# A change to a kernel

A Trainium2 kernel in raw Bass. Each change is traced through the code before it is run; then its result is given, and at the end why.

## The inputs

From the reference program:

~~~python
D_MODEL = 1024
BATCH = 1
SEQ = 512
DEPTH = 2
DEC_BATCH = 8
DEC_SEQ = 1
PAST_LEN = 2048
PAGE_SIZE = 128
N_EVEN = (DEPTH + 1) // 2
N_ODD = DEPTH // 2
D_FF = ((8 * D_MODEL // 3 + 127) // 128) * 128
RMS_EPS = 1e-6
ROPE_THETA = 10000.0
CHUNK = 128
Q_BLOCK = 128
RET_HEADS = 4
RET_DK = D_MODEL // 8
RET_DV = D_MODEL // 4
SSM_HEADS = 16
SSM_HEAD_DIM = 64
SSM_D_INNER = SSM_HEADS * SSM_HEAD_DIM
SSM_STATE = 64
SSM_GROUPS = 2
CONV_W = 4
CONV_DIM = SSM_D_INNER + 2 * SSM_GROUPS * SSM_STATE
HYB_IN = 2 * RET_HEADS * RET_DK + 2 * RET_HEADS * RET_DV + SSM_D_INNER + CONV_DIM + SSM_HEADS
HYB_MIX = RET_HEADS * RET_DV + SSM_D_INNER
MLA_HEADS = 16
Q_LORA = 512
KV_LORA = 256
QK_NOPE = 64
QK_ROPE = 32
V_DIM = 64
MLA_IN = Q_LORA + KV_LORA + QK_ROPE
MLA_SCALE = (QK_NOPE + QK_ROPE) ** -0.5
kernel_name = 'hybrid_retention_ssd_mla_macaron_step'
~~~

The reference program's inputs, by name, type and shape:

~~~text
x_prompt: float32 [1, 512, 1024]
x_sample: float32 [8, 1, 1024]
state_ret: float32 [1, 8, 4, 128, 256]
state_ssm: float32 [1, 8, 16, 64, 64]
state_conv: float32 [1, 8, 3, 1280]
cache_ckv: float32 [1, 160, 128, 256]
cache_krope: float32 [1, 160, 128, 32]
page_table: int32 [8, 16]
norm_ffn1: float32 [2, 1024]
ffn1_w_in: float32 [2, 1024, 5632]
ffn1_w_out: float32 [2, 2816, 1024]
norm_mix: float32 [2, 1024]
norm_ffn2: float32 [2, 1024]
ffn2_w_in: float32 [2, 1024, 5632]
ffn2_w_out: float32 [2, 2816, 1024]
hyb_w_in: float32 [1, 1024, 5392]
hyb_w_out: float32 [1, 2048, 1024]
hyb_conv_w: float32 [1, 4, 1280]
hyb_conv_b: float32 [1, 1280]
hyb_dt_bias: float32 [1, 16]
hyb_a_log: float32 [1, 16]
hyb_d_skip: float32 [1, 16]
hyb_norm_w: float32 [1, 1024]
mla_w_in: float32 [1, 1024, 800]
mla_q_norm_w: float32 [1, 512]
mla_kv_norm_w: float32 [1, 256]
mla_w_uq: float32 [1, 512, 1536]
mla_w_uk: float32 [1, 256, 16, 64]
mla_w_uv: float32 [1, 256, 16, 64]
mla_w_o: float32 [1, 1024, 1024]
final_norm_w: float32 [1024]
~~~

## The kernel

This version passes the check below. Parts that the changes do not touch are left out, as marked.

~~~python
import numpy as np
import concourse.bass as bass
from concourse import mybir
from contextlib import ExitStack
F32 = mybir.dt.float32
F32R = mybir.dt.float32r
I32 = mybir.dt.int32
ALU = mybir.AluOpType
ACT = mybir.ActivationFunctionType
AX = mybir.AxisListType
P = 128
D = 1024
KD = D // P
NP_ = 512
NS = 8
T = NP_ + NS
TH = T // 2
TQ = T // 4
NTT = NP_ // P
FF = 2816
KF = FF // P
# ... lines 22 to 25 left out
RH, RDK, RDV = 4, 128, 256
SH, SHD = 16, 64
CONV_W = 4
XBC = 10
MH, NOPE, ROPE, VD = 16, 64, 32, 64
QL, KVL = 512, 256
MLA_SCALE = (NOPE + ROPE) ** -0.5
NEG = -1e30
R = 4
CW = 4 * P
# ... lines 36 to 41 stand in the diff
V_COLS = 180
NORM_COL = [V_FFN1[0], V_MIX[0], V_FFN2[0], V_FFN1[1], V_MIX[1], V_FFN2[1], V_FINAL]
class Shared:
    pass
class Plan:
    def __init__(self):
        self.n, self.turns = 0, [0, 0]
        self.set_of, self.turn_of = {}, {}
        self.first, self.count = {}, {}
        self.chunks = []
        self.order = []
    def step(self, name, chunks=0, unused=0):
        s = self.n % 2
        self.set_of[name], self.turn_of[name] = s, self.turns[s]
        self.turns[s] += 1
        self.n += 1
        self.first[name], self.count[name] = len(self.chunks), chunks + unused
        for c in range(chunks):
            self.chunks.append((name, c == chunks - 1, True))
        for c in range(unused):
            self.chunks.append((name, False, False))
        self.order.append(name)
# ... lines 64 to 73 stand in the diff
        if ph in FFNS:
            ffn_steps(plan, ph)
        elif ph == "hyb":
            hyb_steps(plan)
        else:
            mla_steps(plan)
    plan.step("final stats")
    while len(plan.chunks) % R:
        plan.chunks.append(("pad", False, False))
    for _ in range(R):
        plan.chunks.append(("pad", False, False))
    return plan
STORES = {"hyb": 4, "mla": 2}
FFNS = ("a0", "b0", "a1", "b1")
PHASES = ("a0", "hyb", "b0", "a1", "mla", "b1")
# ... lines 89 to 96 left out
    for g, after in enumerate(("ssm xT0", "ssm xT1", "ssm prep")):
# ... lines 98 to 165 left out
def program(nc, io, phases=PHASES):
    plan = make_plan(phases)
    NCH = len(plan.chunks)
    BASE = SCRATCH + 128
    cursor = [BASE]
    def at(name, shape, offset, dtype=F32):
        return nc.alloc_sbuf_tensor_at(name, shape, dtype, offset=offset)
    def sb(name, shape, dtype=F32):
# ... lines 174 to 176 left out
    XT, _ = sb("residual", [P, KD, T])
    XHR, XH_OFF = sb("x_high", [P, KD, ROW], F32R)
    XLR, XL_OFF = sb("x_low", [P, KD, ROW], F32R)
    XH, XL = XHR[:, :, 0:T], XLR[:, :, 0:T]
    WRAW, _ = sb("w_raw", [P, R, CW])
    WH, WH_OFF = sb("w_high", [P, R, CW], F32R)
    WL, _ = sb("w_low", [P, R, CW], F32R)
    RSTD, RSTD_OFF = sb("rstd", [P, T])
    SQS, SQS_OFF = sb("square_sums", [P, T])
    cursor[0] += 4 * T
    SQT, SQT_OFF = sb("squares", [P, 2, T])
    VT, VT_OFF = sb("variance", [P, 4, TQ])
    GU, GU_OFF = sb("gate_up", [P, 2, 2, T])
    SGT, SG_OFF = sb("silu_gate", [P, 2, T])
    HT, HT_OFF = sb("hidden", [P, 2, T])
    PV, _ = sb("vectors", [P, V_COLS])
    CON, _ = sb("constants", [P, 5, P])
    REGION = cursor[0]
# ... lines 195 to 202 stand in the diff
    sem = lambda name: stack.enter_context(nc.semaphore(name))
    w_loaded = [sem(f"w_loaded{i}") for i in range(R)]
    w_high = sem("w_high_done")
    w_split = sem("w_split_done")
    w_used = sem("w_used")
    acc_full = [sem(f"acc_full{i}") for i in range(2)]
    acc_free = [sem(f"acc_free{i}") for i in range(2)]
# ... lines 210 to 214 left out
    xh_done, xl_done = sem("x_high_done"), sem("x_low_done")
    stats_full, spread_full = sem("norm_sums_full"), sem("rstd_spread")
    rcp_done, root_done, rstd_done = sem("rcp_done"), sem("root_done"), sem("rstd_done")
    silu_done, hid_done = sem("silu_done"), sem("hidden_done")
    hh_done, hl_done = sem("hidden_high_done"), sem("hidden_low_done")
    dve_seq, act_seq, pool_seq = sem("dve_seq"), sem("act_seq"), sem("pool_seq")
# ... lines 221 to 226 stand in the diff
        return PS[:, bank0(step):bank0(step) + banks, 0:TH]
    def halves(ap):
        return ap.rearrange("p (b t) -> p b t", b=2)
    def wait_full(eng, step, i=None):
        n = plan.turn_of[step] + 1
        eng.wait_ge(acc_full[plan.set_of[step]], n if i is None else n + i)
    def wait_free(eng, step, i=None):
        n = plan.turn_of[step] + 1
        eng.wait_ge(acc_free[plan.set_of[step]], n if i is None else n + i)
    def acquire(pe, step, i=None):
        n = plan.turn_of[step]
        if n:
            pe.wait_ge(acc_free[plan.set_of[step]], n if i is None else n + i)
    nn_of = {}
    for n, ph in enumerate(phases):
        nn_of[ph] = n
    NN = len(phases)
    norm_col = [NORM_COL[PHASES.index(ph)] for ph in phases] + [V_FINAL]
    ffn_index = {f: n for n, f in enumerate(ph for ph in phases if ph in FFNS)}
    def wait_stored(eng, f):
        n = nn_of[f]
        if n and phases[n - 1] in STORES:
            eng.wait_ge(out_stored, 16 * sum(STORES[ph] for ph in phases[:n] if ph in STORES))
    def slot_free(eng, n, i=None, used=0, split=0):
        if n < R:
            return
        step, last, real = plan.chunks[n - R]
        if not real:
            eng.wait_ge(w_split, n - R + 1 if i is None else split * i + (n - R + 1))
        elif last:
            wait_full(eng, step, i)
        else:
            k = plan.used_through(n - R)
            eng.wait_ge(w_used, k if i is None else used * i + k)
    def split_high(act, n, i=None, used=0, split=0, per_slot=0):
        slot = n % R
        k = 16 * (n // R + 1)
        act.wait_ge(w_loaded[slot], k if i is None else 16 * per_slot * i + k)
        slot_free(act, n, i, used, split)
        nc.scalar.activation(WH[:, slot, :], WRAW[:, slot, :], ACT.Copy).then_inc(w_high, 1)
    def split_low(dve, n, i=None, per=0):
        slot = n % R
        dve.wait_ge(w_high, n + 1 if i is None else per * i + (n + 1))
        nc.vector.tensor_tensor(WL[:, slot, :], WRAW[:, slot, :], WH[:, slot, :].bitcast(F32),
                                ALU.subtract).then_inc(w_split, 1)
    def gemm(pe, step, mtiles, ktiles, rhs, i=None, split=0, before_k=None, cols=TH):
        acquire(pe, step, i)
        first, b0 = plan.first[step], bank0(step)
        blocks = [(k, m) for k in range(ktiles) for m in range(mtiles)]
        for c in range((len(blocks) + 3) // 4):
            n = first + c
            slot = n % R
            for j, (k, m) in enumerate(blocks[4 * c:4 * c + 4]):
                if before_k and m == 0:
                    before_k(k)
                if j == 0:
                    pe.wait_ge(w_split, n + 1 if i is None else split * i + (n + 1))
                wh, wl = (w[:, slot, j * P:(j + 1) * P] for w in (WH, WL))
                xh, xl = rhs(k)
                for w, x, start, stop in ((wh, xh, k == 0, False), (wh, xl, False, False),
                                          (wl, xh, False, k == ktiles - 1)):
                    for half in range(2):
                        mm = nc.tensor.matmul(PS[:, b0 + 2 * m + half, 0:cols], w,
                                              x[:, half * cols:(half + 1) * cols], start=start, stop=stop)
            if 4 * c + 4 >= len(blocks):
# ... lines 292 to 297 stand in the diff
        terms = [SQS[:]]
        if nn == 0:
            terms = [SQ0[:, t, :] for t in range(KD)]
            pe.wait_ge(c_loaded, 16)
        if nn == NN:
            terms += [SQT[:, 0, :], SQT[:, 1, :]]
        b0 = bank0(step)
        for n, term in enumerate(terms):
            if nn == 0:
                pe.wait_ge(squares_done, n // 2 + 1)
            elif n:
# ... lines 309 to 311 left out
            for q in range(4):
                mm = nc.tensor.matmul(PS[32 * q:32 * q + 32, b0, TH:TH + TQ], ONES[:, 0:32], term[:, q * TQ:(q + 1) * TQ],
                                      start=n == 0, stop=n == len(terms) - 1)
        mm.then_inc(stats_full, 1)
    def pe_spread(pe, step, nn):
        pe.wait_ge(root_done, nn + 1)
        b0 = bank0(step)
# ... lines 319 to 324 left out
    def first_wait(pe, nn):
        return lambda k: pe.wait_ge(xl_done, KD * nn + k + 1)
    e = Shared()
    e.AFTER, e.GU, e.GU_OFF, e.IDENT, e.NEGM, e.ONES = AFTER, GU, GU_OFF, IDENT, NEGM, ONES
    e.PS, e.PV, e.REGION, e.RSTD, e.SQS_OFF, e.RSTD_OFF = PS, PV, REGION, RSTD, SQS_OFF, RSTD_OFF
    e.SQT_OFF, e.UPTO, e.VT_OFF, e.WH, e.WH_OFF, e.WL = SQT_OFF, UPTO, VT_OFF, WH, WH_OFF, WL
    e.XH, e.XH_OFF, e.XL, e.acc, e.acc_free = XH, XH_OFF, XL, acc, acc_free
    e.acc_full, e.acquire, e.at, e.bank0, e.first_wait = acc_full, acquire, at, bank0, first_wait
    e.gemm, e.halves, e.io, e.nc, e.nn_of = gemm, halves, io, nc, nn_of
    e.out_stored, e.pe_stats, e.phases, e.plan, e.sem = out_stored, pe_stats, phases, plan, sem
    e.w_split, e.w_used, e.wait_free, e.wait_full, e.x_rhs = w_split, w_used, wait_free, wait_full, x_rhs
# ... lines 336 to 338 left out
    block = stack.enter_context(nc.Block())
    @block.sync
    def _(sp):
        def chunk(n):
            if n >= R:
                sp.wait_ge(w_split, n + 1 - R)
            sp.dma_start(WRAW[:, n % R, :], io["weights"][n]).then_inc(w_loaded[n % R], 16)
        def weight_chunks(n0, n1):
            n0, n1 = max(n0, R), NCH if n1 is None else n1
# ... lines 348 to 350 left out
            if n1 // R - n0 // R > 1:
                with sp.Fori(n0 // R, n1 // R) as i:
                    for s in range(R):
                        sp.wait_ge(w_split, R * i + (s + 1 - R))
                        sp.dma_start(WRAW[:, s, :], io["weights"][bass.ds(R * i + s, 1)]
                                     .rearrange("a p n -> (a p) n")).then_inc(w_loaded[s], 16)
                n0 = n1 // R * R
            for n in range(n0, n1):
                chunk(n)
        sp.dma_start(XT[:, 0, :], io["x"][:, 0, :]).then_inc(x_first, 16)
        chunk(0)
        sp.dma_start(XT[:, 1, :], io["x"][:, 1, :]).then_inc(x_loaded[0], 16)
        for pair in range(1, 4):
            tiles = slice(2 * pair, 2 * pair + 2)
            sp.dma_start(XT[:, tiles, :], io["x"][:, tiles, :]).then_inc(x_loaded[pair], 16)
# ... lines 366 to 370 left out
        for t in range(KD):
            sp.wait_ge(y_done, t + 1)
            sp.dma_start(io["y"][:, t, :], XT[:, t, :]).then_inc(y_stored, 16)
        for s in range(R):
            sp.wait_ge(w_loaded[s], 16 * (NCH // R))
        sp.wait_ge(y_stored, 16 * KD)
    @block.tensor
    def _(pe):
        def ffn(f):
            nn = nn_of[f]
# ... lines 381 to 396 stand in the diff
            nc.tensor.matmul(PS[:, b, 0:256], WARM[:, 0:P], WARM[:], start=True, stop=True)
        for ph in phases:
            if ph in FFNS:
                ffn(ph)
            elif ph == "hyb":
                hy.pe(pe)
            else:
                ml.pe(pe)
        acquire(pe, "final stats")
        pe_stats(pe, "final stats", NN)
        pe_spread(pe, "final stats", NN)
    @block.scalar
    def _(act):
        ahead = [0]
        def splits(k):
            for _ in range(k):
                split_high(act, ahead[0])
                ahead[0] += 1
        def squares(nn, pair):
# ... lines 416 to 424 left out
            if nn == NN and pair == 3:
                for m in range(2):
                    act.wait_ge(last_done, m + 1)
                    nc.scalar.activation(SQT[:, m, :], XT[:, 6 + m, :], ACT.Square).then_inc(squares_done, 1)
            else:
                nc.scalar.activation(SQT[:], XT[:, 2 * pair:2 * pair + 2, :], ACT.Square).then_inc(squares_done, 1)
        def highs(nn, pair, tiles=range(2)):
            for m in tiles:
                t = 2 * pair + m
                nc.scalar.activation(XH[:, t, :], XT[:, t, :], ACT.Copy,
                                     scale=PV[:, norm_col[nn] + t:norm_col[nn] + t + 1]).then_inc(xh_done, 1)
# ... lines 436 to 493 stand in the diff
        act.wait_ge(v_loaded, 16)
        act.wait_ge(x_first, 16)
        highs(0, 0, range(1))
        splits(1)
        act.wait_ge(x_loaded[0], 16)
        highs(0, 0, range(1, 2))
# ... lines 500 to 506 left out
        env.splits, env.squares, env.highs, env.stats = splits, squares, highs, stats
# ... lines 508 to 516 left out
    def _(dve):
        ahead = [0]
        seq = [0]
        def splits(k):
            for _ in range(k):
                split_low(dve, ahead[0])
                ahead[0] += 1
# ... lines 524 to 527 left out
        def lows(nn, pair, tiles=range(2)):
            for m in tiles:
                t = 2 * pair + m
                dve.wait_ge(xh_done, KD * nn + t + 1)
                nc.vector.scalar_tensor_tensor(XL[:, t, :], XT[:, t, :],
                                               PV[:, norm_col[nn] + t:norm_col[nn] + t + 1],
                                               XH[:, t, :].bitcast(F32), ALU.mult,
                                               ALU.subtract).then_inc(xl_done, 1)
        def stats(step, nn):
            dve.wait_ge(stats_full, nn + 1)
            link(nc.vector.tensor_scalar(VT[:, 0, :], PS[:, bank0(step), TH:TH + TQ], 1.0 / D, EPS, ALU.mult, ALU.add))
            nc.vector.reciprocal(VT[:, 1, :], VT[:, 0, :]).then_inc(rcp_done, 1)
            if nn == NN:
                dve.wait_ge(spread_full, nn + 1)
            else:
# ... lines 543 to 570 stand in the diff
                for m in range(2):
                    x = halves(XT[:, 2 * pair + m, :])
                    ins = nc.vector.scalar_tensor_tensor(x, acc(step)[:, 2 * m:2 * m + 2, :], scale, x, ALU.mult, ALU.add)
                    ins.then_inc(acc_free[plan.set_of[step]] if m else last_done, 1)
                wait_free(dve, step)
                dve.sem_inc(last_done, 1)
                return
            x = XT[:, 2 * pair:2 * pair + 2, :].rearrange("p m (b t) -> p (m b) t", b=2)
            nc.vector.scalar_tensor_tensor(x, acc(step), scale, x, ALU.mult,
# ... lines 580 to 615 stand in the diff
        nc.vector.memset(WARM[:], 0.0).then_inc(table_set, 1)
        dve.wait_ge(v_loaded, 16)
        dve.wait_ge(x_first, 16)
        lows(0, 0, range(1))
        splits(1)
        dve.wait_ge(x_loaded[0], 16)
# ... lines 622 to 627 left out
        env.splits, env.lows, env.stats, env.residual, env.link, env.seq = splits, lows, stats, residual, link, seq
# ... lines 629 to 642 left out
    def _(pool):
        pool.dma_start(CON[:], io["constants"]).then_inc(c_loaded, 16)
        halves_added = [0]
        def norm_sums(nn):
            for pair in range(4):
# ... lines 648 to 651 left out
                if pair == 0:
                    nc.gpsimd.tensor_tensor(SQS[:], SQT[:, 0, :], SQT[:, 1, :], ALU.add).then_inc(squares_added, 1)
                else:
                    pool.wait_ge(squares_added, q - 4)
                    nc.gpsimd.tensor_tensor(SQS[:], SQS[:], SQT[:, 0, :], ALU.add).then_inc(sum_half, 1)
                    halves_added[0] += 1
                    pool.wait_ge(sum_half, halves_added[0])
                    nc.gpsimd.tensor_tensor(SQS[:], SQS[:], SQT[:, 1, :], ALU.add).then_inc(squares_added, 1)
# ... lines 660 to 662 left out
        for ph in phases:
            if ph in FFNS:
                norm_sums(nn_of[ph] + 1)
            elif ph == "hyb":
                hy.pool(pool, env)
            else:
# ... lines 669 to 678 stand in the diff
def single(w):
    k = w.shape[0]
    return w.reshape(k // 512, 4, P, P).transpose(0, 2, 1, 3).reshape(-1, P, CW)
def columns(v):
    return v.reshape(-1, P).T
def lay_out(q, phases=PHASES):
# ... lines 685 to 687 left out
    for ph in phases:
# ... lines 689 to 691 left out
        elif ph == "hyb":
            wi = a["hyb_w_in"][0]
            groups = pairs(wi[:, :5376]).reshape(21, 4, P, CW)
            groups = list(groups) + [single(np.concatenate([wi[:, 5376:], np.zeros((D, P - SH), f)], 1))]
# ... lines 696 to 735 left out
def hyb_parts(e):
    nc, io, plan, at, sem, PS = e.nc, e.io, e.plan, e.at, e.sem, e.PS
    REGION, ZONE = e.REGION, e.RSTD_OFF
    IDENT, ONES, UPTO, AFTER, NEGM, PV, RSTD = e.IDENT, e.ONES, e.UPTO, e.AFTER, e.NEGM, e.PV, e.RSTD
    acc, bank0, halves = e.acc, e.bank0, e.halves
    wait_full, wait_free, acquire = e.wait_full, e.wait_free, e.acquire
    full = lambda step: e.acc_full[plan.set_of[step]]
    free = lambda step: e.acc_free[plan.set_of[step]]
    nn = e.nn_of["hyb"]
    before = e.phases[nn - 1] if nn else None
    XH, XL = e.XH, e.XL
# ... lines 747 to 757 left out
    RAW = at("qk_unrotated", [P, 2, 2, T], REGION + 41600)
# ... lines 759 to 844 left out
    def pe(pe):
        def transposes(step, items, waits=()):
# ... lines 847 to 931 left out
            def out(h):
                t = h // 2
                return PS[64 * (h % 2):64 * (h % 2) + 64, b + h // 8, (t % 4) * P:(t % 4 + 1) * P]
# ... lines 935 to 983 left out
        def ret_values(h):
            step = ("ret O", h)
            acquire(pe, step)
            wait_free(pe, ("ret S", h))
# ... lines 988 to 1027 left out
        hin(16, before_k=e.first_wait(pe, nn))
        e.pe_stats(pe, ("hin", 16), nn)
        hin(21, before_k=e.spread_at(pe, 6, ("hin", 16), nn))
# ... lines 1031 to 1040 left out
        hin(18, before_k=dt_turns)
        hin(19, before_k=lambda k: pe.wait_ge(dtt_read, 1) if k == 0 else None)
# ... lines 1043 to 1045 left out
        hin(1, before_k=cumulative_logs)
# ... lines 1047 to 1120 left out
        def ret_sample_norm(k):
            if k != 6:
                return
            wait_free(pe, "ssm spread")
# ... lines 1125 to 1141 left out
        hin(11, before_k=ret_sample_norm)
# ... lines 1143 to 1155 left out
    def act(act, a):
        def conv_group(g, last=False):
# ... lines 1158 to 1161 left out
            for m in range(2):
# ... lines 1163 to 1165 left out
                nc.scalar.activation(CACC[:, m, 0:NP_], CR[:, 2 * (g % 2) + m, 0:NP_], ACT.Identity, bias=bias,
                                     scale=w0).then_inc(tap_done, 1)
# ... lines 1168 to 1186 left out
        def choices():
            eye = lambda r0, r1, c0, n, w: IDENT[r0:r1, c0:c0 + n].unsqueeze(2).broadcast_to([r1 - r0, n, w])
            for r0, r1, c0 in ((0, 96, 64), (96, P, 96)):
                nc.scalar.activation(CUR[r0:r1, :].rearrange("p (h i) -> p h i", h=SH), eye(r0, r1, c0, SH, P), ACT.Copy,
                                     scale=-1.0)
# ... lines 1192 to 1217 left out
        nc.scalar.activation(DE[:], DE[:], ACT.Exp, scale=-1.0).then_inc(dt_exp, 1)
# ... lines 1219 to 1235 left out
        step = "ssm prep"
# ... lines 1237 to 1268 left out
        step = "ret sT"
# ... lines 1270 to 1281 left out
        def y_squares(i):
# ... lines 1283 to 1285 left out
            if i == 2:
                wait_free(act, ("ret S", 3))
# ... lines 1288 to 1300 left out
        for h in range(RH):
# ... lines 1302 to 1314 left out
            if h == RH - 1:
                wait_free(act, ("ret O", 3))
# ... lines 1317 to 1332 left out
        for t in range(8):
# ... lines 1334 to 1336 left out
            nc.scalar.activation(YH[:, t, :], XS[:, t, :], ACT.Copy,
                                 scale=PV[:, V_HNORM + t:V_HNORM + t + 1]).then_inc(yh_done, 1)
# ... lines 1339 to 1343 left out
        for t in range(6):
# ... lines 1345 to 1347 left out
            nc.scalar.activation(XH[:, t, 0:NP_], OB[:, t, 0:NP_], ACT.Copy).then_inc(mh_done, 1)
# ... lines 1349 to 1351 left out
        nc.scalar.activation(XH[:, :, NP_:T], OB[:, :, NP_:T], ACT.Copy).then_inc(osh_done, 1)
        for t in range(6, 8):
            act.wait_ge(og_done, 2)
            nc.scalar.activation(XH[:, t, 0:NP_], OB[:, t, 0:NP_], ACT.Copy).then_inc(mh_done, 1)
        a.splits(1)
        for g in range(4):
            a.splits((2, 6, 6, 4)[g])
            if g == 3:
                for p in range(3):
                    act.wait_ge(e.w_used, plan.used_through(plan.first[("hout", 3)] + 4 + p))
# ... lines 1362 to 1367 left out
    def dve(dve, a):
# ... lines 1369 to 1395 left out
        def conv_samples():
# ... lines 1397 to 1402 left out
            nc.vector.tensor_tensor(SCV[:], SCV[:], TAP0[:], ALU.add).then_inc(scv_done, 1)
        def rotate(g, tiles=range(2)):
            wait_free(dve, ("hin", g))
            for m in tiles:
                t = 2 * g + m
                dst = (QT if t < 4 else KT)[:, t % 4, :]
                scale = 1.0 if t < 4 else RDK ** -0.5
                src = RAW[:, g % 2, m, :]
# ... lines 1411 to 1416 left out
                nc.vector.tensor_tensor(dst, dst, ROT[:, m, :], ALU.add).then_inc(rot_done, 1)
# ... lines 1418 to 1436 left out
        step = ("hin", 21)
# ... lines 1438 to 1452 left out
        nc.vector.tensor_tensor(DX[0:NS, NTT, :], PS[0:NS, b, 64:80], bias[0:NS], ALU.add).then_inc(dtt_read, 1)
# ... lines 1454 to 1501 left out
        step = "ssm prep"
# ... lines 1503 to 1669 left out
        step = "ret norm"
# ... lines 1671 to 1680 left out
        step = "ssm norm"
# ... lines 1682 to 1686 left out
        step = "ret spread"
# ... lines 1688 to 1699 left out
        step = "ssm spread"
# ... lines 1701 to 1863 left out
def mla_parts(e):
    nc, io, plan, at, sem, PS = e.nc, e.io, e.plan, e.at, e.sem, e.PS
    REGION, GU_OFF, ZONE = e.REGION, e.GU_OFF, e.RSTD_OFF
    IDENT, NEGM, ONES, PV, RSTD = e.IDENT, e.NEGM, e.ONES, e.PV, e.RSTD
    acc, bank0, halves = e.acc, e.bank0, e.halves
    wait_full, wait_free, acquire = e.wait_full, e.wait_free, e.acquire
    full = lambda step: e.acc_full[plan.set_of[step]]
    free = lambda step: e.acc_free[plan.set_of[step]]
    nn = e.nn_of["mla"]
    before = e.phases[nn - 1] if nn else None
    XH, XL = e.XH, e.XL
# ... lines 1875 to 1943 left out
    OT_TILES = [(0, 4), (4, 7), (7, 8)]
# ... lines 1945 to 1948 left out
    SA, SB = PS[:, bank0(("att S", 1)) + 3, :], PS[:, bank0(("att TO", 0)) + 3, :]
    rl_done, scaled = sem("row_rcp_done"), sem("probs_scaled")
# ... lines 1951 to 1959 left out
    def pe(pe):
        def transposes(step, items, waits=()):
# ... lines 1962 to 1973 left out
        step = "mla cnorm"
# ... lines 1975 to 1993 left out
        for g in range(8):
            e.gemm(pe, ("uq", g), 2, 4, lambda k: (XQH[:, k, :], XQL[:, k, :]),
                   before_k=latent_spread if g == 0 else None)
        step = "smp qlat"
# ... lines 1998 to 2066 left out
        for g in range(4):
            e.gemm(pe, ("uk", g), 2, 2, lambda k: (CKH[:, k, :], CKL[:, k, :]), cols=NP_ // 2,
                   before_k=(lambda k: pe.wait_ge(ck_done, k + 1)) if g == 0 else None)
        for g in range(2):
# ... lines 2071 to 2073 left out
            for ct in range(2):
                n = plan.first[step] + ct
                pe.wait_ge(e.w_split, n + 1)
                for tt in range(NTT):
                    kh, kl = (k[:, ct, tt * P:(tt + 1) * P] for k in (CKH, CKL))
                    wh, wl = e.WH[:, n % R, :], e.WL[:, n % R, :]
# ... lines 2080 to 2100 left out
        def values(h):
            m = h // 2 - 1
            lo, hi = PS[:, bank0(("att TO", h)) + 2, 256:512], SB[:, 256:512]
# ... lines 2104 to 2142 left out
        step = "smp T"
# ... lines 2144 to 2150 left out
        step = "smp O"
# ... lines 2152 to 2160 left out
        def wo_first():
            step = ("wo", 0)
            acquire(pe, step)
            b0 = bank0(step)
            for half in range(2):
                cols = slice(half * TH, (half + 1) * TH)
                if half:
                    pe.wait_ge(ol_done, 4)
                for k in range(KD):
                    n = plan.first[step] + k // 2
                    for m in range(2):
# ... lines 2172 to 2176 left out
                        wh, wl = (w[:, n % R, j * P:(j + 1) * P] for w in (e.WH, e.WL))
# ... lines 2178 to 2184 left out
    def act(act, a):
# ... lines 2186 to 2189 left out
        for g in range(2):
# ... lines 2191 to 2195 left out
            for m in range(2):
                t = 2 * g + m
                nc.scalar.activation(XQH[:, t, :], CQF[:, t, :], ACT.Copy,
                                     scale=PV[:, V_QNORM + t:V_QNORM + t + 1]).then_inc(xqh_done, 1)
# ... lines 2200 to 2215 left out
        step = "smp qlat"
# ... lines 2217 to 2261 left out
        def turned_high(v):
            t0, t1 = OT_TILES[v]
# ... lines 2264 to 2337 left out
        step = ("min", 3)
# ... lines 2339 to 2343 left out
        step = "mla cnorm"
# ... lines 2345 to 2455 left out
        step = "smp qT"
# ... lines 2457 to 2500 left out
        step = "smp T"
# ... lines 2502 to 2508 left out
        step = "smp O"
# ... lines 2510 to 2566 left out
    half = ROPE // 2
# ... lines 2568 to 2601 left out
    return tuple(np.ascontiguousarray(g) for g in got)
~~~

## The check

Each version is built for the chip and then run in the instruction-level simulator with its race detector on. The run must end, and the outputs must be finite and agree with the reference within bounds. A version can fail by a data race, a semaphore race, a deadlock, NaN or inf, wrong values, a read of memory that it has not written, or a refusal by the build. The simulator fills memory that was never written with NaN and refuses most reads of bytes that still belong to an earlier tile.

## Change 1, to the kernel above

~~~diff
--- before.py
+++ after.py
@@ -36,6 +36,32 @@
 BLOB = 2 * KVL + ROPE
 SCRATCH = 8192
 ROW = 576
+SECTIONS = ((0, 6), (6, 12), (12, 18), (18, 22))
+OUT_NAMES = ("out a", "out b", "out c", "out")
+PLAIN_GROUPS = (0, 1, 2, 3, 5)
+S_GROUPS = [g for g in range(KF) if g not in PLAIN_GROUPS]
+KFS = 12
+def ffn_order(f):
+    def inner(*groups):
+        return [(f, "in", g) for g in groups]
+    def out(section, g):
+        return [(f, OUT_NAMES[section], g)]
+    order = inner(0, 1, 2, 3, 4, 5)
+    for s in (0, 1):
+        a = SECTIONS[s + 1][0]
+        order += inner(a) + out(s, 0) + inner(a + 1, a + 2) + out(s, 1) + inner(a + 3) + out(s, 2)
+        order += inner(a + 4, a + 5) + out(s, 3)
+    for g in range(4):
+        order += inner(18 + g) + out(2, g)
+    return order + [(f, "out", g) for g in range(4)]
+def section_of(step):
+    if step[1] == "in":
+        return next(n for n, (lo, hi) in enumerate(SECTIONS) if lo <= step[2] < hi)
+    return OUT_NAMES.index(step[1])
+def hidden_tile(g):
+    n = section_of((None, "in", g))
+    return 6 * (n % 2) + g - SECTIONS[n][0]
+T_ORDER = (0, 2, 1, 3)
 V_FFN1, V_MIX, V_FFN2 = (0, 24), (8, 32), (16, 40)
 V_FINAL, V_CONVW, V_CONVB, V_DSKIP, V_HNORM, V_QNORM, V_KVNORM, V_DTB, V_ALOG, V_KEND = 48, 56, 96, 106, 114, 122, 126, 128, 144, 160
 V_SEL = 176
@@ -64,10 +90,9 @@
     def used_through(self, n):
         return sum(1 for _, last, used in self.chunks[:n + 1] if used and not last)
 def ffn_steps(plan, f):
-    for g in range(KF):
-        plan.step((f, "in", g), 4)
-    for g in range(4):
-        plan.step((f, "out", g), 11, 1)
+    for step in ffn_order(f):
+        lo, hi = SECTIONS[section_of(step)]
+        plan.step(step, 4 if step[1] == "in" else (hi - lo) // 2)
 def make_plan(phases):
     plan = Plan()
     for ph in phases:
@@ -195,8 +220,20 @@
     IDENT, ONES, UPTO, AFTER, NEGM = (CON[:, i, :] for i in range(5))
     WARM = at("warm_up", [P, 256], GU_OFF)
     HH_OFF = (REGION + 127) // 256 * 256 + 128
-    HH = at("hidden_high", [P, KF, ROW], HH_OFF, F32R)[:, :, 0:T]
-    HL = at("hidden_low", [P, KF, ROW], HH_OFF + (KF * ROW * 4 + 255) // 256 * 256, F32R)[:, :, 0:T]
+    HL_OFF = HH_OFF + KFS * ROW * 4
+    TM_OFF = HL_OFF + KFS * ROW * 4
+    SM_OFF = TM_OFF + 2 * 4 * 2 * ROW * 4
+    SR_OFF = SM_OFF + 2 * 3 * CW * 4
+    HH = at("hidden_high", [P, KFS, ROW], HH_OFF, F32R)[:, :, 0:T]
+    HL = at("hidden_low", [P, KFS, ROW], HL_OFF, F32R)[:, :, 0:T]
+    XG = at("x_scaled", [P, KD, T], HH_OFF + 4 * ROW * 4)
+    TR = at("x_sums", [P, 4, 2, T], HL_OFF + 4 * ROW * 4)
+    TMH = at("x_sums_high", [P, 4, 2, ROW], TM_OFF, F32R)[:, :, :, 0:T]
+    TML = at("x_sums_low", [P, 4, 2, ROW], TM_OFF + 4 * 2 * ROW * 4, F32R)[:, :, :, 0:T]
+    SMH = at("w_sums_high", [P, 3, CW], SM_OFF, F32R)
+    SML = at("w_sums_low", [P, 3, CW], SM_OFF + 3 * CW * 4, F32R)
+    SR = at("w_sums", [P, 2, CW], SR_OFF)
+    XU = at("partial_products", [P, 3, TH], SQT_OFF)
     SQ0 = at("first_squares", [P, KD, T], REGION + (2 * KF - KD) * T * 4)
     PS = nc.alloc_psum_tensor("psum", [P, 8, 512], F32)
     stack = ExitStack()
@@ -221,6 +258,10 @@
     out_stored = sem("outputs_stored")
     y_done, y_stored = sem("y_done"), sem("y_stored")
     last_done = sem("last_residual_done")
+    x_scaled, x_summed = sem("x_scaled_or_sum_high_done"), sem("x_sum_or_sum_low_done")
+    s_sum, s_high, s_low = sem("w_sums_done"), sem("w_sums_high_done"), sem("w_sums_low_done")
+    product_done, copied = sem("product_5_6_3_done"), sem("product_1_5_6_copied")
+    evicted = sem("up_half_gate_added_scaled")
     def bank0(step):
         return 4 * plan.set_of[step]
     def acc(step, banks=4):
@@ -292,6 +333,44 @@
                 mm.then_inc(acc_full[plan.set_of[step]], 1)
             else:
                 mm.then_inc(w_used, 1)
+    def s_index(step):
+        return len(S_GROUPS) * ffn_index[step[0]] + S_GROUPS.index(step[2])
+    def kind(step):
+        return "O" if step[1] != "in" else "P" if step[2] in PLAIN_GROUPS else "S"
+    def strassen(pe, step):
+        acquire(pe, step)
+        n, b0, j = plan.first[step], bank0(step), s_index(step)
+        zb, yb, xb = b0, b0 + 1, b0 + 2
+        def ring(c):
+            pe.wait_ge(w_split, n + c + 1)
+            return WH[:, (n + c) % R, :], WL[:, (n + c) % R, :]
+        def sums(s):
+            pe.wait_ge(s_low, 3 * j + s + 1)
+            return SMH[:, s, :], SML[:, s, :]
+        def block(r, half):
+            cols = slice(half * TH, (half + 1) * TH)
+            return lambda kp: (XH[:, 2 * kp + r, cols], XL[:, 2 * kp + r, cols])
+        def tsum(t):
+            cols = lambda kp: slice(kp % 2 * TH, (kp % 2 + 1) * TH)
+            return lambda kp: (TMH[:, t, kp // 2, cols(kp)], TML[:, t, kp // 2, cols(kp)])
+        def product(bank, w, rhs, fresh):
+            for kp in range(4):
+                wh, wl = (v[:, kp * P:(kp + 1) * P] for v in w)
+                xh, xl = rhs(kp)
+                nc.tensor.matmul(PS[:, bank, 0:TH], wh, xh, start=fresh and kp == 0, stop=False, skip_group_check=True)
+                nc.tensor.matmul(PS[:, bank, 0:TH], wh, xl, start=False, stop=False, skip_group_check=True)
+                mm = nc.tensor.matmul(PS[:, bank, 0:TH], wl, xh, start=False, stop=kp == 3, skip_group_check=True)
+            return mm
+        product(xb, ring(0), block(0, 0), True).then_inc(w_used, 1)
+        product(yb, sums(0), tsum(0), True).then_inc(product_done, 1)
+        pe.wait_ge(copied, 3 * j + 1)
+        product(xb, sums(1), tsum(1), False).then_inc(product_done, 1)
+        product(zb, ring(1), block(1, 0), True).then_inc(w_used, 1)
+        pe.wait_ge(copied, 3 * j + 3)
+        product(xb, ring(2), tsum(2), False).then_inc(w_used, 1)
+        product(yb, sums(2), block(1, 1), False).then_inc(product_done, 1)
+        pe.wait_ge(evicted, 3 * j + 1)
+        product(xb, ring(3), tsum(3), False).then_inc(acc_full[plan.set_of[step]], 1)
     def x_rhs(k):
         return XH[:, k, :], XL[:, k, :]
     def pe_stats(pe, step, nn):
@@ -381,16 +460,22 @@
             gemm(pe, (f, "in", 0), 2, KD, x_rhs, before_k=first_wait(pe, nn))
             pe_stats(pe, (f, "in", 0), nn)
             gemm(pe, (f, "in", 1), 2, KD, x_rhs, before_k=spread_at(pe, 3, (f, "in", 0), nn))
-            with pe.Fori(0, (KF - 2) // 2) as i:
-                for g in (2, 3):
-                    gemm(pe, (f, "in", g), 2, KD, x_rhs, i, 8)
-            done = KF * (ffn_index[f] + 1)
-            h_rhs = lambda k: (HH[:, k, :], HL[:, k, :])
-            for g in (0, 1):
-                gemm(pe, (f, "out", g), 2, KF, h_rhs,
-                     before_k=(lambda k: pe.wait_ge(hl_done, done - KF + k + 1)) if g == 0 else None)
-            for g in (2, 3):
-                gemm(pe, (f, "out", g), 2, KF, h_rhs)
+            order = ffn_order(f)
+            pe_steps(order[2:])
+        def pe_steps(steps):
+            for step in steps:
+                f = step[0]
+                if kind(step) == "P":
+                    gemm(pe, step, 2, KD, x_rhs)
+                elif kind(step) == "S":
+                    if step[2] == S_GROUPS[0]:
+                        pe.wait_ge(x_summed, 8 * (ffn_index[f] + 1))
+                    strassen(pe, step)
+                else:
+                    lo, hi = SECTIONS[section_of(step)]
+                    t0, n0 = hidden_tile(lo), KF * ffn_index[f] + lo
+                    gemm(pe, step, 2, hi - lo, lambda k: (HH[:, t0 + k, :], HL[:, t0 + k, :]),
+                         before_k=(lambda k: pe.wait_ge(hl_done, n0 + k + 1)) if step[2] == 0 else None)
         pe.wait_ge(table_set, 2)
         b = bank0((phases[0], "in", 1)) if phases[0] in FFNS else 4
         for _ in range(6):
@@ -436,58 +521,129 @@
         def roots(nn):
             act.wait_ge(rcp_done, nn + 1)
             nc.scalar.activation(VT[:, 2, :], VT[:, 1, :], ACT.Sqrt).then_inc(root_done, 1)
-        def stats(step, nn):
-            roots(nn)
+        def spread(step, nn):
             act.wait_ge(spread_full, nn + 1)
             b0 = bank0(step)
             nc.scalar.activation(RSTD[:].rearrange("p (q t) -> p q t", q=4), PS[:, b0:b0 + 4, TH:TH + TQ],
                                  ACT.Copy).then_inc(rstd_done, 1)
-        def silu(f, g, i=None):
-            wait_free(act, (f, "in", g), i)
+        def stats(step, nn):
+            roots(nn)
+            spread(step, nn)
+        def silu(step):
+            f, _, g = step
+            if kind(step) == "S":
+                act.wait_ge(evicted, 3 * s_index(step) + 3)
+            else:
+                wait_free(act, step)
             nc.scalar.activation(SGT[:, g % 2, :], GU[:, g % 2, 0, :], ACT.Silu).then_inc(silu_done, 1)
-        def hidden_high(f, g, i=None):
-            n = KF * ffn_index[f] + g + 1
-            act.wait_ge(hid_done, n if i is None else 2 * i + n)
-            out = HH[:, g, :] if i is None else HH[:, bass.ds(2 * i + g, 1), :]
-            src = HT[:, g % 2, :] if i is None else HT[:, g % 2:g % 2 + 1, :]
-            nc.scalar.activation(out, src, ACT.Copy).then_inc(hh_done, 1)
+        def hidden_high(step):
+            f, _, g = step
+            act.wait_ge(hid_done, KF * ffn_index[f] + g + 1)
+            nc.scalar.activation(HH[:, hidden_tile(g), :], HT[:, g % 2, :], ACT.Copy).then_inc(hh_done, 1)
+        def scaled(f, tiles):
+            for t in tiles:
+                c = norm_col[nn_of[f]] + t
+                nc.scalar.activation(XG[:, t, :], XT[:, t, :], ACT.Copy, scale=PV[:, c:c + 1]).then_inc(x_scaled, 1)
+        def t_highs(f, *turns):
+            for turn in turns:
+                t = T_ORDER[turn]
+                act.wait_ge(x_summed, 8 * ffn_index[f] + turn + 1)
+                nc.scalar.activation(TMH[:, t], TR[:, t], ACT.Copy).then_inc(x_scaled, 1)
+        def copy_product1(step):
+            act.wait_ge(w_used, plan.used_through(plan.first[step]))
+            nc.scalar.activation(XU[:, 0, :], PS[:, bank0(step) + 2, 0:TH], ACT.Copy).then_inc(copied, 1)
+        def copy_product5(step):
+            act.wait_ge(product_done, 3 * s_index(step) + 1)
+            nc.scalar.activation(XU[:, 2, :], PS[:, bank0(step) + 1, 0:TH], ACT.Copy).then_inc(copied, 1)
+        def copy_products16(step):
+            act.wait_ge(product_done, 3 * s_index(step) + 2)
+            nc.scalar.activation(XU[:, 1, :], PS[:, bank0(step) + 2, 0:TH], ACT.Copy).then_inc(copied, 1)
+        def sum_high(step, s):
+            act.wait_ge(s_sum, 4 * s_index(step) + (1, 2, 4)[s])
+            nc.scalar.activation(SMH[:, s, :], SR[:, (0, 1, 1)[s], :], ACT.Copy).then_inc(s_high, 1)
+        def split_a21(step):
+            act.wait_ge(s_sum, 4 * s_index(step) + 3)
+            splits(1)
+        def during_s(prev, cur, nxt):
+            late = kind(prev) == "S"
+            if late:
+                splits(1)
+                silu(prev)
+                copy_product1(cur)
+                split_a21(cur)
+                hidden_high(prev)
+                copy_product5(cur)
+                splits(1)
+                copy_products16(cur)
+                sum_high(cur, 2)
+                splits(3)
+                return
+            splits(1)
+            copy_product1(cur)
+            splits(1)
+            if kind(prev) == "P":
+                silu(prev)
+            copy_product5(cur)
+            if kind(prev) == "P":
+                hidden_high(prev)
+            copy_products16(cur)
+            if kind(nxt) == "S":
+                sum_high(nxt, 0)
+                sum_high(nxt, 1)
+            else:
+                splits(3 if kind(nxt) == "P" else 2)
+        def during_plain(prev, cur, nxt):
+            if prev:
+                silu(prev)
+            splits(1)
+            if prev:
+                hidden_high(prev)
+            sum_high(nxt, 0)
+            sum_high(nxt, 1)
+            splits(1)
+            sum_high(nxt, 2)
+            split_a21(nxt)
         def ffn(f):
             nn = nn_of[f]
-            for g in (0, 1):
+            order = ffn_order(f)
+            for g in range(3):
+                step = order[g]
                 splits(2 if g else 4)
                 if g == 0:
-                    stats((f, "in", 0), nn)
-                silu(f, g)
+                    roots(nn)
+                    wait_stored(act, f)
+                    scaled(f, range(0, 4))
+                    spread(step, nn)
+                    scaled(f, range(4, 8))
+                if g == 1:
+                    t_highs(f, 0, 1)
+                silu(step)
                 if g:
                     splits(1)
-                else:
-                    wait_stored(act, f)
-                hidden_high(f, g)
+                if g == 1:
+                    t_highs(f, 2)
+                hidden_high(step)
                 if g:
                     splits(1)
-            base = ahead[0]
-            with act.Fori(0, (KF - 2) // 2) as i:
-                for g in (2, 3):
-                    n = base + 4 * (g - 2)
-                    go = lambda m: split_high(act, m, i, 6, 8, 2)
-                    go(n)
-                    go(n + 1)
-                    silu(f, g, i)
-                    go(n + 2)
-                    hidden_high(f, g, i)
-                    go(n + 3)
-            ahead[0] += 4 * (KF - 2)
+                if g == 1:
+                    t_highs(f, 3)
+            during_plain(None, order[3], order[4])
+            for n in range(4, len(order) - 5):
+                (during_s if kind(order[n]) == "S" else during_plain)(*order[n - 1:n + 2])
+            silu(order[-6])
+            splits(2)
+            hidden_high(order[-6])
+            splits(2)
             for g in range(4):
-                splits(10)
+                splits(1)
                 if nn + 1 < NN or g < 3:
                     wait_free(act, (f, "out", g))
                 squares(nn + 1, g)
                 if nn + 1 < NN:
                     splits(1)
                     highs(nn + 1, g)
+                elif g < 3:
                     splits(1)
-                elif g < 3:
-                    splits(2)
         act.dma_start(PV[:], io["vectors"]).then_inc(v_loaded, 16)
         act.wait_ge(table_set, 1)
         nc.scalar.activation(VT[:, 1, 0:1], VT[:, 0, 0:1], ACT.Copy)
@@ -543,28 +699,141 @@
                 dve.wait_ge(rstd_done, nn + 1)
         def rstd4():
             return halves(RSTD[:]).unsqueeze(1).broadcast_to([P, 2, 2, TH])
-        def gate_up(f, g, i=None):
-            step = (f, "in", g)
-            wait_full(dve, step, i)
+        def gate_up(step):
+            g = step[2]
+            wait_full(dve, step)
             out = GU[:, g % 2].rearrange("p m (b t) -> p (m b) t", b=2)
             for m in range(2):
                 ins = nc.vector.tensor_tensor(out[:, 2 * m:2 * m + 2, :], acc(step)[:, 2 * m:2 * m + 2, :],
                                               halves(RSTD[:]), ALU.mult)
             ins.then_inc(acc_free[plan.set_of[step]], 1)
-        def product(f, g, i=None):
-            n = KF * ffn_index[f] + g + 1
-            dve.wait_ge(silu_done, n if i is None else 2 * i + n)
+        def up_second(step):
+            j = s_index(step)
+            out = GU[:, step[2] % 2, 1, TH:T]
+            dve.wait_ge(w_used, plan.used_through(plan.first[step] + 2))
+            dve.wait_ge(copied, 3 * j + 2)
+            nc.vector.tensor_tensor(out, PS[:, bank0(step) + 2, 0:TH], XU[:, 2, :], ALU.add).then_inc(evicted, 1)
+            dve.wait_ge(evicted, 3 * j + 1)
+            nc.vector.tensor_tensor(out, out, RSTD[:, TH:T], ALU.mult)
+        def gate(step):
+            j = s_index(step)
+            out = GU[:, step[2] % 2, 0, :]
+            dve.wait_ge(product_done, 3 * j + 3)
+            dve.wait_ge(copied, 3 * j + 3)
+            nc.vector.tensor_tensor(halves(out), acc(step)[:, 0:2, :], XU[:, 0:2, :], ALU.add).then_inc(evicted, 1)
+            dve.wait_ge(evicted, 3 * j + 2)
+            nc.vector.tensor_tensor(out, out, RSTD[:], ALU.mult).then_inc(evicted, 1)
+        def up_first(step):
+            wait_full(dve, step)
+            nc.vector.tensor_tensor(GU[:, step[2] % 2, 1, 0:TH], PS[:, bank0(step) + 2, 0:TH], RSTD[:, 0:TH],
+                                    ALU.mult).then_inc(acc_free[plan.set_of[step]], 1)
+        def product(step):
+            f, _, g = step
+            if kind(step) == "S":
+                wait_free(dve, step)
+            dve.wait_ge(silu_done, KF * ffn_index[f] + g + 1)
             nc.vector.tensor_tensor(HT[:, g % 2, :], SGT[:, g % 2, :], GU[:, g % 2, 1, :],
                                     ALU.mult).then_inc(hid_done, 1)
-        def hidden_low(f, g, i=None):
-            n = KF * ffn_index[f] + g + 1
-            dve.wait_ge(hh_done, n if i is None else 2 * i + n)
-            if i is None:
-                out, hi, src = HL[:, g, :], HH[:, g, :], HT[:, g % 2, :]
+        def hidden_low(step):
+            f, _, g = step
+            dve.wait_ge(hh_done, KF * ffn_index[f] + g + 1)
+            t = hidden_tile(g)
+            nc.vector.tensor_tensor(HL[:, t, :], HT[:, g % 2, :], HH[:, t, :].bitcast(F32),
+                                    ALU.subtract).then_inc(hl_done, 1)
+        def t_sums(f):
+            n = 8 * ffn_index[f]
+            b11, b12 = XG[:, 0:KD:2, 0:TH], XG[:, 0:KD:2, TH:T]
+            b21, b22 = XG[:, 1:KD:2, 0:TH], XG[:, 1:KD:2, TH:T]
+            t1, t2, t3, t4 = (TR[:, t].rearrange("p a (b t) -> p (a b) t", b=2) for t in range(4))
+            dve.wait_ge(x_scaled, 12 * ffn_index[f] + KD)
+            nc.vector.tensor_tensor(t1, b12, b11, ALU.subtract).then_inc(x_summed, 1)
+            nc.vector.tensor_tensor(t3, b12, b22, ALU.subtract).then_inc(x_summed, 1)
+            dve.wait_ge(x_summed, n + 1)
+            nc.vector.tensor_tensor(t2, b22, t1, ALU.subtract).then_inc(x_summed, 1)
+            dve.wait_ge(x_summed, n + 3)
+            nc.vector.tensor_tensor(t4, b21, t2, ALU.subtract).then_inc(x_summed, 1)
+        def t_lows(f, *turns):
+            for turn in turns:
+                t = T_ORDER[turn]
+                dve.wait_ge(x_scaled, 12 * ffn_index[f] + KD + turn + 1)
+                nc.vector.tensor_tensor(TML[:, t], TR[:, t], TMH[:, t].bitcast(F32), ALU.subtract).then_inc(x_summed, 1)
+        def sum_low(step, s):
+            dve.wait_ge(s_high, 3 * s_index(step) + s + 1)
+            nc.vector.tensor_tensor(SML[:, s, :], SR[:, (0, 1, 1)[s], :], SMH[:, s, :].bitcast(F32),
+                                    ALU.subtract).then_inc(s_low, 1)
+        def raw(step, c):
+            n = plan.first[step] + c
+            dve.wait_ge(w_loaded[n % R], 16 * (n // R + 1))
+            return WRAW[:, n % R, :]
+        def sums123(step):
+            j = s_index(step)
+            a21, a22 = raw(step, 2), raw(step, 3)
+            nc.vector.tensor_tensor(SR[:, 0, :], a21, a22, ALU.add).then_inc(s_sum, 1)
+            a11 = raw(step, 0)
+            dve.wait_ge(s_sum, 4 * j + 1)
+            nc.vector.tensor_tensor(SR[:, 1, :], SR[:, 0, :], a11, ALU.subtract).then_inc(s_sum, 1)
+            nc.vector.tensor_tensor(a21, a21, a11, ALU.subtract).then_inc(s_sum, 1)
+        def sum4(step):
+            a12 = raw(step, 1)
+            nc.vector.tensor_tensor(SR[:, 1, :], a12, SR[:, 1, :], ALU.subtract).then_inc(s_sum, 1)
+        def during_s(prev, cur, nxt):
+            late = kind(prev) == "S"
+            if late:
+                up_first(prev)
+                sum4(cur)
+                splits(1)
+                product(prev)
+                splits(1)
+                hidden_low(prev)
+                splits(1)
+                sum_low(cur, 2)
+                splits(2)
+                up_second(cur)
+                splits(1)
+                gate(cur)
+                return
+            splits(1)
+            if kind(prev) == "P":
+                gate_up(prev)
             else:
-                tile = bass.ds(2 * i + g, 1)
-                out, hi, src = HL[:, tile, :], HH[:, tile, :], HT[:, g % 2:g % 2 + 1, :]
-            nc.vector.tensor_tensor(out, src, hi.bitcast(F32), ALU.subtract).then_inc(hl_done, 1)
+                residual(prev, prev[2], 0.5)
+            if kind(nxt) == "S":
+                if kind(prev) == "P":
+                    product(prev)
+                    hidden_low(prev)
+                sums123(nxt)
+                splits(1)
+                sum_low(nxt, 0)
+                up_second(cur)
+                sum_low(nxt, 1)
+                gate(cur)
+                return
+            splits(1)
+            if kind(prev) == "P":
+                product(prev)
+                hidden_low(prev)
+            splits(1)
+            up_second(cur)
+            splits(1)
+            gate(cur)
+            if kind(nxt) == "P":
+                up_first(cur)
+                splits(1)
+        def during_plain(prev, cur, nxt):
+            if prev:
+                if kind(cur) == "O":
+                    up_first(prev)
+                product(prev)
+            sums123(nxt)
+            splits(1)
+            if prev:
+                hidden_low(prev)
+            sum_low(nxt, 0)
+            sum_low(nxt, 1)
+            sum4(nxt)
+            splits(1)
+            sum_low(nxt, 2)
+            splits(1)
         def residual(step, pair, scale):
             wait_full(dve, step)
             if step == (phases[-1], "out", 3):
@@ -580,36 +849,41 @@
                                            ALU.add).then_inc(acc_free[plan.set_of[step]], 1)
         def ffn(f):
             nn = nn_of[f]
-            for g in (0, 1):
+            order = ffn_order(f)
+            for g in range(3):
+                step = order[g]
                 splits(2 if g else 4)
                 if g == 0:
-                    stats((f, "in", 0), nn)
-                gate_up(f, g)
+                    stats(step, nn)
+                gate_up(step)
+                if g == 1:
+                    t_lows(f, 0, 1)
                 if g:
                     splits(1)
-                product(f, g)
+                product(step)
                 if g:
                     splits(1)
                 else:
                     wait_stored(dve, f)
-                hidden_low(f, g)
-            base = ahead[0]
-            with dve.Fori(0, (KF - 2) // 2) as i:
-                for g in (2, 3):
-                    n = base + 4 * (g - 2)
-                    split_low(dve, n, i, 8)
-                    split_low(dve, n + 1, i, 8)
-                    gate_up(f, g, i)
-                    split_low(dve, n + 2, i, 8)
-                    product(f, g, i)
-                    split_low(dve, n + 3, i, 8)
-                    hidden_low(f, g, i)
-            ahead[0] += 4 * (KF - 2)
+                hidden_low(step)
+                if g == 0:
+                    t_sums(f)
+                if g == 1:
+                    t_lows(f, 2, 3)
+            during_plain(None, order[3], order[4])
+            for n in range(4, len(order) - 5):
+                (during_s if kind(order[n]) == "S" else during_plain)(*order[n - 1:n + 2])
+            up_first(order[-6])
+            product(order[-6])
+            splits(2)
+            hidden_low(order[-6])
+            splits(2)
+            residual(order[-5], 3, 0.5)
             for g in range(4):
-                splits(10)
+                splits(1)
                 residual((f, "out", g), g, 0.5)
                 if nn + 1 < NN or g < 3:
-                    splits(2)
+                    splits(1)
                 if nn + 1 < NN:
                     lows(nn + 1, g)
         nc.vector.memset(VT[:, 0, 0:1], 0.0).then_inc(table_set, 1)
@@ -669,10 +943,18 @@
                 ml.pool(pool, env)
     stack.close()
 def ffn_chunks(w_in, w_out):
-    a = w_in.reshape(4, 2, P, 2, KF, P).transpose(4, 0, 2, 1, 3, 5).reshape(-1, P, CW)
+    v = w_in.reshape(4, 2, P, 2, KF, P)
+    plain = v.transpose(4, 0, 2, 1, 3, 5).reshape(KF, -1, P, CW)
+    blocks = v.transpose(4, 3, 1, 2, 0, 5).reshape(KF, -1, P, CW)
     b = w_out.reshape(11, 2, P, 4, 2, P).transpose(3, 0, 2, 1, 4, 5).reshape(4, 11, P, CW)
-    b = np.concatenate([b, np.zeros((4, 1, P, CW), b.dtype)], 1).reshape(-1, P, CW)
-    return [a, b]
+    out = []
+    for _, name, g in ffn_order(None):
+        if name == "in":
+            out.append(blocks[g] if g in S_GROUPS else plain[g])
+        else:
+            lo, hi = SECTIONS[OUT_NAMES.index(name)]
+            out.append(b[g, lo // 2:hi // 2])
+    return out
 def pairs(w):
     k, n = w.shape
     return w.reshape(k // 256, 2, P, n // 256, 2, P).transpose(3, 0, 2, 1, 4, 5).reshape(-1, P, CW)
~~~

### Trace

1. Diff by hunk.
- Constants and order: `SECTIONS`, `PLAIN_GROUPS`, `ffn_order`, `hidden_tile`; 12 hidden tiles replace 22.
- `ffn_steps`: 38 steps per FFN. Inner steps have 4 chunks; outer steps have 3, or 2 in the last section.
- SBUF: HH and HL shrink. XG, TR, TMH, TML, SMH, SML and SR are new; XU lies over SQT.
- Nine semaphores are added.
- PE: `strassen` uses banks b0 to b0+2; `pe_steps` replaces the loop.
- ACT and DVE: copies, sums, splits and evictions interleaved per step.
- `ffn_chunks`: block-ordered weights for S groups, outer weights by section.

2. Space. From 8320, the unpadded buffers total 110480 bytes, so REGION is 118800. HH_OFF is 118912. HH and HL take 27648 each, TM 36864, SM 12288, SR 4096: 108544 in all, ending at 227456. The line that rounds `sb` is left out. With every `sb` buffer rounded to 256, REGION is 120224, HH_OFF 120448 and the end 228992. The Trainium skill gives 224 KiB active, 229376 bytes. Both fit.

3. Order and sets. Indices 0 to 6 are in0 to in6, 7 is out a 0, 8 and 9 are in7 and in8, 10 is out a 1. Index 32 is in21, 33 is out c 3, 34 to 37 are out 0 to 3. Thirty-eight is even, as was the old 26, so later phases keep their bank sets.

4. Algebra. `blocks` gives chunks A11, A12, A21, A22. With S1 = A21+A22, S2 = S1-A11, chunk 2 = A21-A11, S4 = A12-S2, and T1 = B12-B11, T2 = B22-T1, T3 = B12-B22, T4 = B21-T2: zb+XU0 = P2+P1 = C11; yb+XU1 = P5+P3+P1+P6 = C12; xb+XU2 = P1+P6+P7+P5 = C22; xb+A22·T4 = C21. Two negations cancel in P7. `tsum` uses `kp // 2, cols(kp)`, which matches `(a b)` in `t_sums`. Values agree.

5. PSUM. Is xb written while ACT or DVE reads it? P1 is read by `copy_product1`; P6 follows `copied, 3*j+1`. `copy_products16` waits `product_done` 3j+2, and P7 follows `copied` 3j+3. `up_second` waits for chunk 2's `w_used`, and the last product waits `evicted` 3j+1. yb is copied at 3j+2, before S4's product. `gate` reads zb and yb after `product_done` 3j+3, when only xb remains to be written. Only the first product in each bank has `start`; later ones use `start=False`, which by the Trainium skill's PSUM page adds where the written bit is set. No other start hits those banks, so the sums hold.

6. Split counts, ordinary cases. Three early rounds each split four chunks (in1, in2, in3). `during_plain(None, in3, in4)` splits in4 chunks 0 to 2 on both engines; n=4 begins with chunk 3, then in5: ACT 1+3, DVE 1+1+1+1. At n=6, out a 0 gets ACT 1+2 and DVE 1+1+1. At n=8, in8 gets one chunk each. At n=9 (late) in8 gets chunks 1, 2, 3, then three of out a 1 on both engines. Equal everywhere.

7. Tail. n=32 covers out c 3. The tail's 2+2 cover out 0 and out 1; the four rounds give eight: out 2, out 3 and four of the next phase. In the final FFN there are seven, three into the pads. The last load needs `w_split` NCH-R, the real count rounded up to four, at most real+3. SP therefore ends.

8. Overwriting `WRAW` in place: can SP reload the slot early, or ACT split it too early? `split_a21` waits `s_sum` 4j+3, and its chunk is index 2 in both paths. DVE then waits `w_high`. SP reloads only after `w_split` of that chunk. `sum4` reads chunk 1 before the DVE split of chunk 1, also in the late path (`sum4(cur)` then `splits(1)`). The in-place write follows `s_sum` 4j+1, when S1 is done.

9. SR, SMH and SML reuse. `sum4` overwrites S2 after `sum_low` 1, which waits `s_high` 3j+2. For the next step `sum_high(nxt, 0)` and 1 come after `copy_products16(cur)`, whose wait proves PE has read SMH 0 and 1; SMH 2 is rewritten only after `silu(prev)`, whose `evicted` 3j+3 follows `product_done` 3j+3. Counts stay in order j by j.

10. Deadlock at the late step n=9. PE needs `sums(2)`: DVE `sum_low(cur, 2)`, after ACT `copy_products16` and `sum_high`. Those need P6, which needs sums 0 and 1 made in step 8, and `sum_high(cur, 2)` also needs DVE's `sum4(cur)`, which follows `up_first(prev)`. DVE then splits out a 1 chunks 0 and 1, whose WH slots free at in8's rings 0 and 1, before `up_second`. Out chunk 2's slot frees at ring 2, also before PE needs `evicted`. No cycle. At n=4 DVE reaches `up_second` before in5 chunk 3, which ACT can split only after in4's `acc_full`; that also closes.

11. XU, GU, SGT, HT. `copy_product1` overwrites XU0 only after the previous S step's `silu`, which waits `evicted` 3j+3, the later of gate's increments. `product` waits `wait_free`, incremented by `up_first`, so its same-engine GU reads have a semaphore. HT and SGT of g-2 are consumed: `hidden_low` waits `hh_done`, and `product(prev)` stands before `gate(cur)`.

12. Aliases. XG spans HH tiles 4 to 11 and TR the same in HL. `t_sums` and `t_lows` finish before group 4's hidden write, the first at tile 4. In the next FFN, `scaled` follows `rcp_done`, thus the PE statistics after all earlier reads of HH, and follows `wait_stored`. SQ0 covers REGION+74880 to 91520, inside TML, which is written after the first statistics; TMH ends below it. XU lies over SQT, whose Pool sums precede `stats_full`.

13. Hidden tiles. Section 2 rewrites tiles 0 to 5 from in12, after out a 3 on PE; section 3 rewrites 6 to 9 after out b 3. Out a 0 waits `hl_done` 6, fed by in5 during in6; out c 0 needs in17, handled during out b 3. Each outer step gets one residual: index 33 by `residual(order[-5], 3, 0.5)`, whose `acc_free` lets out 1 acquire set 1.

14. Weighing. No fault is found. The riskiest access is the in-place A21 write in `WRAW`, closed by `act.wait_ge(s_sum, 4 * s_index(step) + 3)`; next is xb's reuse, closed by `pe.wait_ge(evicted, 3 * j + 1)`. The residual doubt is the hidden code of the hybrid and latent phases and the tight space. The forecast is a pass.

Verdict before the run: it passes the check (chance of passing: 82 in 100).

### Result

The version passed the check. It also gave the right result on a Trainium2 chip.

## Why change 1 passed

A near version failed with a data race:

~~~text
RaceCondition: Single-core race (core 0)
READ(w_raw_52) without proper synchronization with prior op WRITE(w_raw_52) which is DVE instruction #76, but this READ is only synchronized with DVE instructions through #75.
Prior Instruction I-24039 : DVE TensorTensor out=[dt.float32@w_raw_52_set+1024:[[2048, 128], [1, 512]]] in=[dt.float32@w_raw_52_set+1024:[[2048, 128], [1, 512]], dt.float32@w_raw_52_set:[[2048, 128], [1, 512]]] op=AluOpType.subtract  update:S[w_sums_done]++1
[cut]
~~~

From that version to this one:

~~~diff
--- before.py
+++ after.py
@@ -594,6 +594,4 @@
                 splits(3 if kind(nxt) == "P" else 2)
         def during_plain(prev, cur, nxt):
-            if kind(cur) == "P" and prev:
-                splits(1)
             if prev:
                 silu(prev)
~~~

The most fragile access is the in-place `nc.vector.tensor_tensor(a21, a21, a11, ALU.subtract)` on a `WRAW` slot that ACT must also split. It holds because `split_a21` waits `act.wait_ge(s_sum, 4 * s_index(step) + 3)`, and because the next chunk in ACT's running count `ahead` is then chunk 2. In `during_plain` two calls of `splits(1)` take chunks 0 and 1 first.

The near version adds `splits(1)` under `if kind(cur) == "P" and prev:`. The only such call has cur = in5, with prev = in4 and nxt = in6. `during_s` for in4 has already split all of in5, so the extra call takes in6's chunk 0. The next `splits(1)` takes chunk 1, and the one after `sum_high(nxt, 1)` takes chunk 2. `split_a21` then guards chunk 3.

That unguarded ACT read has only passed the `s_sum` 4j+2 wait in `sum_high`, one increment short of the in-place write. The message fits: the write is at `w_raw_52_set+1024`, slot 2, updates `w_sums_done`, and the read is synchronized only through #75, not #76. The reader is not named, so ACT's split of in6's chunk 2 is the likely one. The rule comes from the code's counters and the message.

The trace in hindsight. One count proved false: step 1 says nine semaphores are added, but the diff adds eight; the verdict does not rest on it. Step 8 decided it: it names the in-place write and the `s_sum` 4j+3 wait, and says "its chunk is index 2 in both paths". Step 6 supplies most of the counts behind that. It does not print the trip with cur = in5, where the near version broke; recounted, ACT and DVE there each split in6's chunks 0, 1 and 2.

Step 2's padded total rests on the left-out body of `sb`. The later phases, which step 14 leaves in doubt, are also left out. The pass settles both doubts for the build and simulator, and the right result on the chip supports it there.

To carry over. When a weight chunk is rewritten in place and split by a running counter, count every split call on each path, so that the call behind the guarding wait lands on exactly the rewritten chunk.
